# A change to a kernel

A Trainium2 kernel in raw Bass. Each change is traced through the code before it is run; then its result is given, and at the end why.

## The inputs

From the reference program:

~~~python
D_MODEL = 1024
BATCH = 1
SEQ = 512
DEPTH = 1
DEC_BATCH = 8
DEC_SEQ = 4
PAST_LEN = 4096
PAGE_SIZE = 128
CONF_DIM = D_MODEL // 2
CONF_KW = 31
SSM_DINNER = D_MODEL
SSM_HEADDIM = 64
SSM_HEADS = SSM_DINNER // SSM_HEADDIM
SSM_GROUPS = 2
SSM_DSTATE = 128
SSM_KW = 4
SSM_CHUNK = 128
SSM_CONV_DIM = SSM_DINNER + 2 * SSM_GROUPS * SSM_DSTATE
GMLP_DIM = D_MODEL // 2
GMLP_GROUPS = 4
GMLP_CHUNK = 128
D_FF = 2816
FFN_KW = 3
N_BRANCH = 3
EPS = 1e-6
IN_DIM = 2 * CONF_DIM + SSM_DINNER + SSM_CONV_DIM + SSM_HEADS + 2 * GMLP_DIM
kernel_name = "hybrid_conformer_ssd_gmlp_decoder_step"
~~~

The reference program's inputs, by name, type and shape:

~~~text
x_prompt: float32 [1, 512, 1024]
x_sample: float32 [8, 4, 1024]
state_conv_a: float32 [1, 8, 30, 512]
state_ssm: float32 [1, 8, 16, 64, 128]
state_conv_ssm: float32 [1, 8, 3, 1536]
state_conv_ffn: float32 [1, 8, 2, 2816]
norm1_g: float32 [1, 1024]
w_in: float32 [1, 1024, 4624]
w_gate: float32 [1, 1024, 3072]
b_gate: float32 [1, 3072]
conf_conv_w: float32 [1, 31, 512]
conf_conv_b: float32 [1, 512]
conf_ln_g: float32 [1, 512]
conf_ln_b: float32 [1, 512]
conf_w_out: float32 [1, 512, 1024]
ssm_conv_w: float32 [1, 4, 1536]
ssm_conv_b: float32 [1, 1536]
ssm_dt_bias: float32 [1, 16]
ssm_a_log: float32 [1, 16]
ssm_d: float32 [1, 16]
ssm_norm_g: float32 [1, 1024]
ssm_w_out: float32 [1, 1024, 1024]
gmlp_ln_g: float32 [1, 512]
gmlp_ln_b: float32 [1, 512]
gmlp_w_s: float32 [1, 4, 128, 128]
gmlp_b_s: float32 [1, 4, 128]
gmlp_w_out: float32 [1, 512, 1024]
w_o: float32 [1, 1024, 1024]
norm2_g: float32 [1, 1024]
ffn_w_up: float32 [1, 1024, 5632]
ffn_conv_w: float32 [1, 3, 2816]
ffn_conv_b: float32 [1, 2816]
ffn_w_down: float32 [1, 2816, 1024]
final_norm_g: float32 [1024]
~~~

## The kernel

This version passes the check below. Parts that the changes do not touch are left out, as marked.

~~~python
from contextlib import ExitStack
import numpy as np
import concourse.bass as bass
from concourse import mybir
F32 = mybir.dt.float32
F32R = mybir.dt.float32r
ACT = mybir.ActivationFunctionType
ALU = mybir.AluOpType
P = 128
D, SEQ, NB, TS = 1024, 512, 8, 4
SMP = NB * TS
TOK = SEQ + SMP
HALF = TOK // 2
KD = D // P
CONF, CKW = 512, 31
HEADS, HD, STATE, SKW, XBC = 16, 64, 128, 4, 1536
FF, FKW = 2816, 3
NF = FF // P
FFA = 12
FFB = NF - FFA
CH = 128
NCH = SEQ // CH
EPS = 1e-6
SLOTS = 4
WARM = (24, 2, 3, 8)
SAMPLES_AFTER = (0, 0, 0, 1, 1, 2, 2, 2)
H0_BUFS = 4
TAPS_A = (7, 7)
TAPS_V = 6
TAPS_U = (3, 5, 5, 2)
TAPS_X = (5, 4, 5, 2, 3, 2, 2, 3, 3, 3, 1, 0)
TAPS_G2 = 3
GMLP_LOADS = 2 + NB
HEADS_AFTER = (0, 0, 0, 0, 0, 2, 2, 0, 2, 2, 2, 0, 2, 2, 2, 0, 0)
ELEM = KD * P
PHASES = [
# ... lines 37 to 50 left out
    def __init__(self, name, quads, kb, per_block, quad0, pair0):
        self.name, self.quads, self.kb, self.per_block = name, quads, kb, per_block
        self.quad0, self.pair0 = quad0, pair0
        self.pairs_per_quad = 2 // per_block
    def pair(self, i, s):
        if self.per_block == 2:
            return i + self.pair0
        return i * 2 + (self.pair0 + s // 2)
    def acc(self, s):
        return s // 2 if self.per_block == 2 else s % 2
def phases():
    out, q, p = {}, 0, 0
    for name, quads, kb, per_block in PHASES:
        out[name] = Phase(name, quads, kb, per_block, q, p)
        q += quads
        p += quads * (2 // per_block)
    return out
PARAM_BLOCKS = [("norm1_g", KD), ("b_gate", 3 * KD), ("conf_w", 4 * CKW), ("conf_b", 4), ("conf_ln_g", 4),
# ... lines 69 to 75 left out
N_PARAM = _n
def line(k):
    return k - 1 + SEQ + NB * (k - 1 + TS)
def loop(e, lo, hi, body):
    if hi - lo == 1:
        body(lo)
    elif hi > lo:
        with e.Fori(lo, hi) as i:
            body(i)
def wait(e, sem, value):
    if isinstance(value, int) and value <= 0:
        return
    e.wait_ge(sem, value)
def pick(t, j):
    if isinstance(j, int):
        return t[:, j]
    v = t[:, bass.ds(j, 1)]
    names = "abcdef"[:len(v.shape) - 2]
    return v.rearrange(f"p o {' '.join(names)} -> p (o {names[0]}) {' '.join(names[1:])}")
def build(nc, ins, outs):
    ph = phases()
    order = [x[0] for x in PHASES]
    with ExitStack() as ctx:
        def sb(name, shape, dt=F32):
            return ctx.enter_context(nc.sbuf_tensor(name, shape, dt))
        sems = {}
        def sem(name):
            if name not in sems:
                sems[name] = ctx.enter_context(nc.semaphore(name))
            return sems[name]
# ... lines 106 to 131 left out
        with ExitStack() as early:
            part0, part1, part2 = (early.enter_context(nc.sbuf_tensor(f"part{n}", [P, 8 * TOK], F32))
# ... lines 134 to 165 left out
        def param(name, j):
            if isinstance(j, int):
                return params[:, PARAM_AT[name] + j:PARAM_AT[name] + j + 1]
            return params[:, bass.ds(j + PARAM_AT[name], 1)]
        def T(r, n=TOK):
            return temps[:, r, 0:n]
        def head_decay(h):
            return T(2 + h % 4, SEQ)
        dt_rows = temps[0:HEADS, 5, 0:TOK]
        def norm_block(j):
            return T((4, 5, 2, 3)[j % 4])
        accs = ctx.enter_context(nc.psum_tensor("accs", [P, 2, 2, 512], F32))
        misc = ctx.enter_context(nc.psum_tensor("misc", [P, 4, 512], F32))
        stat = misc[:, 0:2, 0:HALF]
        def acc(a):
            return accs[:, a, :, 0:HALF]
        def halves(ap):
            return ap.rearrange("p (h n) -> p h n", h=2)
        def acc_pieces(a):
            return [accs[:, a, 0, 0:HALF], accs[:, a, 1, 0:SEQ - HALF],
                    accs[:, a, 1, SEQ - HALF:HALF].rearrange("p (b t) -> p b t", b=NB)]
        def samples(ln, start, k):
            return ln[:, start:start + NB * (k - 1 + TS)].rearrange("p (b t) -> p b t", b=NB)
        def acc_tails(a, k):
            n = k - 1
            v = accs[:, a, 1, SEQ - HALF - n:HALF - n + TS] if n < TS else None
            return v.rearrange("p (g t) -> p g t", t=TS)[:, :, 0:n]
        def line_pieces(ln, k):
            return [ln[:, k - 1:k - 1 + HALF], ln[:, k - 1 + HALF:k - 1 + SEQ],
                    samples(ln, k - 1 + SEQ, k)[:, :, k - 1:]]
        def conv_pieces(cv, k):
            return [cv[:, 0:HALF], cv[:, HALF:SEQ], samples(cv, SEQ, k)[:, :, k - 1:]]
# ... lines 198 to 218 left out
        def load_quad(sp, p, i):
            for s in range(SLOTS):
                src, j = w_src(p.name, i, s)
                n = p.kb[s] * P
                wait(sp, w_lo[s], i + p.quad0)
                ap = src[j] if isinstance(j, int) else src[bass.ds(j, 1)].rearrange("o p n -> (o p) n")
                sp.dma_start(w_raw[:, s, 0:n], ap).then_inc(w_landed[s], 16)
        def load_phase(sp, name, first=0):
            p = ph[name]
            loop(sp, first, p.quads, lambda i: load_quad(sp, p, i))
        def split_hi(act, p, i, s):
            n = p.kb[s] * P
            act.wait_ge(w_landed[s], i * 16 + (p.quad0 + 1) * 16)
            act.activation(w_split[:, s, 0, 0:n], w_raw[:, s, 0:n], ACT.Copy).then_inc(w_hi[s], 1)
        def split_lo(e, p, i, s):
            n = p.kb[s] * P
            e.wait_ge(w_hi[s], i + (p.quad0 + 1))
            e.tensor_tensor(w_split[:, s, 1, 0:n], w_raw[:, s, 0:n], w_split[:, s, 0, 0:n].bitcast(F32),
                               ALU.subtract).then_inc(w_lo[s], 1)
        def head_groups():
            out, h = [], 0
            for n in HEADS_AFTER:
                out.append(range(h, h + n))
                h += n
            assert h == HEADS
            return out
        def sample_groups():
            out, b = [], 0
            for n in SAMPLES_AFTER:
                out.append(range(b, b + n))
                b += n
            assert b == NB
            return out
# ... lines 252 to 261 left out
        def after(p):
            at = order.index(p.name)
            return (ph[order[at + 1]], 0) if at + 1 < len(order) else None
        def act_phase(act, name, evac, unroll=False, between=None):
            p = ph[name]
            if unroll:
                for i in range(p.quads - 1):
                    act_quad(act, p, i, (p, i + 1), evac, between)
            else:
                loop(act, 0, p.quads - 1, lambda i: act_quad(act, p, i, (p, i + 1), evac, between))
            act_quad(act, p, p.quads - 1, after(p), evac, between)
# ... lines 273 to 291 left out
        def pe_phase(pe, name, rhs, ready=None):
            p = ph[name]
            if ready is not None:
                pe_quad(pe, p, 0, rhs, ready)
            loop(pe, 0 if ready is None else 1, p.quads, lambda i: pe_quad(pe, p, i, rhs))
        def tokens(half):
            return slice(half * HALF, (half + 1) * HALF)
        def h_rhs(s, k, part, half):
            return h_split[:, k, part, tokens(half)]
        def gmlp_at(k):
            return k, 4 + k
        def conf_at(k):
            return 8 + k, 12 + k
        def ssm_at(k):
            return 16 + k, k
        def mixed_at(k):
            return (8 + k, 12 + k) if k < 4 else (k - 4, k)
        def parts_of(at):
            return lambda j: (branch[:, at(j)[0]], branch[:, at(j)[1]])
        def h_parts(j):
            return h_split[:, j, 0], h_split[:, j, 1]
        def nth(name):
            return ("n1", "gl", "cf", "ns", "n2", "nf").index(name) + 1
        def branch_rhs(at):
            return lambda s, k, part, half: branch[:, at(k)[part], tokens(half)]
        def merge_rhs(at):
            return lambda s, k, part, half: (h_rhs if s % 2 == 0 else branch_rhs(at))(s, k, part, half)
        def down_rhs(kb):
            return lambda s, k, part, half: branch[:, 12 * part + kb * (s % 2) + k, tokens(half)]
        def sum_bank(b, g):
            return (0, 3, 1)[(2 * b + g) % 3]
        def decayed(e, b, g):
            hv = h0[b % H0_BUFS][:, g * 512:(g + 1) * 512].rearrange("p (h d) -> p h d", h=8)
            last = T(5, 512).rearrange("p (h i) -> p h i", h=HEADS)[:, g * 8:(g + 1) * 8, TS * b + TS - 1:TS * b + TS]
            return e.tensor_tensor(hv, hv, last.to_broadcast([P, 8, HD]), ALU.mult)
# ... lines 327 to 369 left out
            def load_h0(b):
                sp.dma_start(h0[b % H0_BUFS], ins["state_ssm"][b]).then_inc(sem(f"h0_landed{b % H0_BUFS}"), 16)
# ... lines 372 to 408 left out
                def quad(i, ahead):
                    for r in range(2):
                        work(i, r)
                        if ahead is not None:
                            split_lo(pool, ahead[0], ahead[1], 2 * r)
                            split_lo(pool, ahead[0], ahead[1], 2 * r + 1)
                loop(pool, 0, p.quads - 1, lambda i: quad(i, (p, i + 1)))
                quad(p.quads - 1, after(p))
            def nothing(i, r):
                pass
            def history(hist, f, par, k, conv, taps, done):
                wait(pool, conv, f * taps - taps)
                pool.tensor_copy(samples(temps[:, par], k - 1 + SEQ, k)[:, :, 0:k - 1], pick(hist, f)).then_inc(done, 1)
            def tails(tail, f, par, k, done):
                n = k - 1
                dst = pick(tail, f)
                pool.tensor_copy(dst[:, 0:n], temps[:, par, SEQ:SEQ + n]).then_inc(done, 1)
                pool.tensor_copy(dst[:, n:].rearrange("p (b t) -> p b t", b=NB),
                                 samples(temps[:, par], n + SEQ, k)[:, :, TS:]).then_inc(done, 1)
            pool.memset(eps[:, :], EPS).then_inc(sem("eps_set"), 1)
            pool.memset(temps[0:64, 5, 0:TOK], 0.0).then_inc(sem("rows_zero"), 1)
            pool.memset(line_a[:, :, 0:CKW - 1], 0.0).then_inc(sem("zeros_a"), 1)
            def lo_odd(name, dst):
                for j in range(1, KD, 2):
                    pool.wait_ge(sem(name + "_hi"), j + 1)
                    hi, lo = dst(j)
                    pool.tensor_tensor(lo, norm_block(j), hi.bitcast(F32), ALU.subtract).then_inc(sem(name + "_lo_odd"), 1)
            split_lo(pool, ph["A"], 0, 0)
            split_lo(pool, ph["A"], 0, 1)
            lo_odd("n1", h_parts)
            split_lo(pool, ph["A"], 0, 2)
            split_lo(pool, ph["A"], 0, 3)
            pool.wait_ge(acc_free[1], 4)
            pool.memset(temps[:, 0:2, 0:SKW - 1], 0.0).then_inc(sem("zeros_x"), 1)
            def merge(name):
                p = ph[name]
                def work(i, r):
                    j = i * 2 + r
                    pool.wait_ge(acc_free[0], p.pair(i, 2 * r) + 1)
                    pool.wait_ge(acc_free[1], p.pair(i, 2 * r) + 1)
                    pool.tensor_tensor(T(2), T(r), T(2), ALU.mult).then_inc(sem("gated"), 1)
                    pool.wait_ge(sem("gated"), j + 1)
                    pool.tensor_tensor(pick(mixed, j), pick(mixed, j), T(2), ALU.add).then_inc(sem("merged"), 1)
                pool_phase(name, work)
            for s in range(SLOTS):
                split_lo(pool, ph["G0"], 0, s)
            def decay_states(b):
                if b == 0:
                    pool.wait_ge(sem("s_exp"), 2)
                pool.wait_ge(sem("s_off"), b + 1)
                decayed(pool, b, 0).then_inc(sem("h0_decayed"), 1)
            p = ph["Z"]
            for i in range(p.quads):
                for s in range(SLOTS):
                    q, j = (p, i + 1) if i + 1 < p.quads else after(p)
                    split_lo(pool, q, j, s)
                    for b in sample_groups()[4 * i + s]:
                        decay_states(b)
            pool.wait_ge(sem("stored_h"), 16)
            lo_odd("ssm", parts_of(ssm_at))
            merge("G1")
            pool_phase("WO", nothing)
            lo_odd("n2", h_parts)
            pool.memset(temps[:, 0:2, 0:FKW - 1], 0.0).then_inc(sem("zeros_f"), 1)
            history(hist_f, 0, 0, FKW, sem("f_conv"), FKW, sem("f_hist"))
            history(hist_f, 1, 1, FKW, sem("f_conv"), FKW, sem("f_hist"))
            def up(name, f0):
                p = ph[name]
                def work(i, r):
                    f = i * 2 + (f0 + r)
                    pool.wait_ge(acc_free[0], p.pair(i, 2 * r) + 1)
                    tails(tail_f, f, r, FKW, sem("tail_f"))
                    if not (isinstance(f, int) and f + 2 >= NF):
                        history(hist_f, i * 2 + (f0 + r + 2), r, FKW, sem("f_conv"), FKW, sem("f_hist"))
                pool_phase(name, work)
            up("U1", 0)
            pool_phase("D1", nothing)
            up("U2", FFA)
            pool_phase("D2", nothing)
        @block.scalar
        def _(act):
            def hi_blocks(name, n, src, dst):
                for j in range(n):
                    act.wait_ge(sem(name + "_f32"), j + 1)
                    act.activation(dst(j), src(j), ACT.Copy).then_inc(sem(name + "_hi"), 1)
            def sqrt_table():
                act.activation(rms_scratch[:, 0:1], eps[:, 0:1], ACT.Sqrt)
            def root(name, width):
                act.wait_ge(sem("rms_sum"), nth(name))
                act.activation(rms[:, 0], misc[:, 3, 0:6], ACT.Sqrt, bias=eps[:, 0:1], scale=1.0 / width)\
                    .then_inc(sem("rms_root"), 1)
            act.wait_ge(sem("eps_set"), 1)
            sqrt_table()
            for j in range(KD):
                act.wait_ge(sem(f"x_landed{j}"), 16)
                if j >= 2:
                    act.wait_ge(sem("n1_added"), max(j - 2, 1))
                act.activation(T(j % 2), xbc[:, j], ACT.Square).then_inc(sem("n1_sq"), 1)
            root("n1", D)
            split_hi(act, ph["A"], 0, 0)
            split_hi(act, ph["A"], 0, 1)
            hi_blocks("n1", KD, norm_block, lambda j: h_split[:, j, 0])
            split_hi(act, ph["A"], 0, 2)
            split_hi(act, ph["A"], 0, 3)
            def evac_a(i, s):
                if s % 2 == 0:
                    wait(act, acc_free[1], 2 * i + s // 2 - 1)
                    act.activation(halves(T(s // 2)), acc(0), ACT.Sigmoid).then_inc(acc_free[0], 1)
            act_phase(act, "A", evac_a, unroll=True)
            def evac_vu(i, s):
                a = s % 2
                act.activation(halves((v_sb if i == 0 else u_sb)[:, s]), acc(a), ACT.Gelu_apprx_tanh)\
                    .then_inc(acc_free[a], 1)
            act_phase(act, "VU", evac_vu, unroll=True)
            def to_line(a, r, k):
                for n, (src, dst) in enumerate(zip(acc_pieces(a), line_pieces(temps[:, r], k))):
                    ins_ = act.activation(dst, src, ACT.Copy)
                ins_.then_inc(acc_free[a], 1)
            def silu_x(j):
                cv = temps[:, 2 + j % 2]
                act.wait_ge(sem("x_conv"), (SKW - 1) * (j + 1))
                act.activation(xbc[:, j, 0:SEQ], cv[:, 0:SEQ], ACT.Silu, bias=param("ssm_b", j))
                act.activation(xbc[:, j, SEQ:TOK].rearrange("p (b t) -> p b t", b=NB),
                               conv_pieces(cv, SKW)[2], ACT.Silu, bias=param("ssm_b", j)).then_inc(sem("xbc_done"), 1)
            def evac_x(i, s):
                b = 4 * i + s
                wait(act, sem("x_conv"), (SKW - 1) * (b - 1))
                if b < 2:
                    act.wait_ge(acc_free[1], 4)
                act.activation(tail_x[:, b].rearrange("p (g t) -> p g t", g=NB + 1), acc_tails(s % 2, SKW), ACT.Copy)\
                    .then_inc(sem("tail_x"), 1)
                act.activation(samples(temps[:, s % 2], SKW - 1 + SEQ, SKW)[:, :, 0:SKW - 1], hist_x[:, b], ACT.Copy)
                to_line(s % 2, s % 2, SKW)
                act.wait_ge(acc_free[s % 2], ph["X"].pair(i, s) + 1)
                if b < 2:
                    act.wait_ge(sem("zeros_x"), 1)
                n = line(SKW) - SKW + 1
                act.activation(T(2 + s % 2, n), temps[:, s % 2, 0:n], ACT.Copy, scale=param("ssm_w", b * SKW))\
                    .then_inc(sem("x_first"), 1)
            def beside_x(i, s):
                b = 4 * i + s
                if b >= 1:
                    silu_x(b - 1)
                if b == 1:
                    root("gl", CONF)
                if b == 2:
                    act.wait_ge(sem("dt_sum"), 1)
                    act.activation(dt_rows[:, 0:SEQ], misc[0:HEADS, 2], ACT.Copy)
                    act.activation(dt_rows[:, SEQ:TOK], misc[0:HEADS, 1, 0:SMP], ACT.Copy).then_inc(sem("dt_rows"), 1)
                if b == 5:
                    act.wait_ge(sem("dt_abs"), 1)
                    act.activation(small[:, EXPN], small[:, ABS], ACT.Exp, scale=-1.0).then_inc(sem("dt_exp"), 1)
                    act.activation(bias_rows[:, 1], bias_rows[:, 1], ACT.Exp).then_inc(sem("dt_exp"), 1)
                if b == 6:
                    for c in range(NCH):
                        act.wait_ge(sem("v_turned"), c + 1)
                        act.activation(vnat[:, c], misc[:, c], ACT.Copy).then_inc(sem("vnat"), 1)
                if b == 8:
                    act.wait_ge(sem("v_turned"), NCH + 1)
                    act.activation(vnat[0:SMP, NCH], misc[0:SMP, 0], ACT.Copy).then_inc(sem("vnat"), 1)
                if b >= 10:
                    gmlp_hi(2 * (b - 10))
                    gmlp_hi(2 * (b - 10) + 1)
            def gmlp_hi(g):
                act.wait_ge(sem("gm_f32"), g + 1)
                act.activation(branch[:, gmlp_at(g)[0]], u_sb[:, g], ACT.Copy).then_inc(sem("gm_hi"), 1)
            act.wait_ge(sem("hist_landed"), 32)
            act_phase(act, "X", evac_x, unroll=True, between=beside_x)
            silu_x(11)
            def evac_branch(name, g, n0):
                def evac(i, s):
                    j = i * 2 + s // 2
                    if s % 2 == 0:
                        if g == 2:
                            wait(act, acc_free[1], ph["G2"].pair0 + j - 1 if j >= 2 else 0)
                        else:
                            wait(act, sem("merged"), j + (n0 - 1))
                        act.activation(halves(T(s // 2)), acc(0), ACT.Sigmoid,
                                       bias=param("b_gate", i * 2 + (8 * g + s // 2))).then_inc(acc_free[0], 1)
                    elif g == 1:
                        wait(act, sem("merged"), j + n0)
                        act.activation(halves(T(2)), acc(1), ACT.Copy).then_inc(acc_free[1], 1)
                return evac
            def beside_g2(i, s):
                if (i, s) == (0, 2):
                    act.wait_ge(sem("to_end_arg"), 2)
                    act.activation(small[:, TO_END], small[:, TO_END], ACT.Exp).then_inc(sem("dec_exp"), 1)
                    act.activation(small[:, DECAY, 0:NCH * HEADS], small[:, TOTAL, 0:NCH * HEADS], ACT.Exp)\
                        .then_inc(sem("dec_exp"), 1)
                if (i, s) == (0, 2):
                    act.wait_ge(sem("a_turned"), 1)
                    act.activation(a_split[0:HEADS, 0:SEQ], misc[0:HEADS, 2], ACT.Copy)
                    act.activation(a_split[0:HEADS, SEQ:TOK], misc[0:HEADS, 3, 256:256 + SMP], ACT.Copy)\
                        .then_inc(sem("a_hi"), 1)
                if (i, s) == (2, 0):
                    root("cf", CONF)
                if (i, s) in ((2, 2), (2, 3)):
                    for j in (2 * s - 4, 2 * s - 3):
                        act.wait_ge(sem("cf_scaled"), j + 1)
                        act.wait_ge(sem("stored_a"), 16 * 8)
                        act.activation(ca[:, j], ca[:, j], ACT.Silu, bias=param("conf_ln_b", j))\
                            .then_inc(sem("cf_f32"), 1)
                        act.wait_ge(sem("cf_f32"), j + 1)
                        act.activation(branch[:, conf_at(j)[0]], ca[:, j], ACT.Copy).then_inc(sem("cf_hi"), 1)
                if i == 3:
                    act.wait_ge(sem("cf_lo"), 4)
                    act.wait_ge(sem("xb_turned"), s + 1)
                    act.activation(bnat[:, s], misc[:, 2, 0:2 * STATE], ACT.Copy).then_inc(sem("bnat"), 1)
            act.wait_ge(sem("xbc_done"), 12)
            p = ph["G2"]
            ev = evac_branch("G2", 2, 0)
            for i in range(p.quads):
                act_quad(act, p, i, (p, i + 1) if i + 1 < p.quads else after(p), ev, beside_g2)
            groups = head_groups()
            def beside_g0(i, s):
                for h in groups[4 * i + s]:
                    act.wait_ge(sem("diff"), h + 1)
                    act.activation(head_decay(h), head_decay(h), ACT.Exp).then_inc(sem("pair_decay"), 1)
                    if h >= 4:
                        act.wait_ge(sem("y_head"), h - 3)
                    act.activation(c_dec[h % 4], misc[:, h % 2], ACT.Exp).then_inc(sem("a_exp"), 1)
            ev = evac_branch("G0", 0, 0)
            p = ph["G0"]
            for i in range(p.quads):
                act_quad(act, p, i, (p, i + 1) if i + 1 < p.quads else after(p), ev, beside_g0)
            act.wait_ge(sem("merged"), 8)
            def evac_z(i, s):
                b = 4 * i + s
                wait(act, sem("yz"), b - 1)
                act.activation(halves(T(s % 2)), acc(s % 2), ACT.Silu).then_inc(acc_free[s % 2], 1)
            def beside_z(i, s):
                if (i, s) == (0, 1):
                    act.wait_ge(sem("xb_turned"), NCH + 1)
                    act.activation(b_stack[0:32], misc[0:SMP, 2, 0:2 * STATE], ACT.Copy)
                    act.activation(b_stack[32:64], misc[0:SMP, 2, 0:2 * STATE], ACT.Copy).then_inc(sem("bnat"), 1)
                if (i, s) == (0, 2):
                    act.wait_ge(sem("s_diff"), 1)
                    act.activation(temps[0:SMP, 4, 0:512], temps[0:SMP, 4, 0:512], ACT.Exp).then_inc(sem("s_exp"), 1)
                    act.activation(T(5, 512), misc[:, 0], ACT.Exp).then_inc(sem("s_exp"), 1)
                    act.wait_ge(sem("xw"), NCH + 1)
                    act.activation(xw_stack[0:32], xw_s, ACT.Copy)
                    act.activation(xw_stack[64:96], xw_s, ACT.Copy).then_inc(sem("xw_hi"), 1)
            act_phase(act, "Z", evac_z, unroll=True, between=beside_z)
            sqrt_table()
            root("ns", D)
            hi_blocks("ssm", KD, norm_block, lambda j: branch[:, ssm_at(j)[0]])
            ev = evac_branch("G1", 1, 8)
            p = ph["G1"]
            act_quad(act, p, 0, (p, 1), ev)
            loop(act, 1, 3, lambda i: act_quad(act, p, i, (p, i + 1), ev))
            def merged_hi(blocks):
                for j in blocks:
                    act.wait_ge(sem("merged"), 9 + j)
                    act.activation(branch[:, mixed_at(j)[0]], mixed[:, j], ACT.Copy).then_inc(sem("mx_hi"), 1)
            merged_hi(range(4))
            act_quad(act, p, 3, after(p), ev)
            merged_hi(range(4, KD))
            act_phase(act, "WO", lambda i, s: None, unroll=True)
            sqrt_table()
            root("n2", D)
            hi_blocks("n2", KD, norm_block, lambda j: h_split[:, j, 0])
            def up(name, f0):
                p = ph[name]
                def quad(i, ahead):
                    for r in range(2):
                        f = i * 2 + (f0 + r)
                        s = 2 * r
                        act.wait_ge(acc_full[0], p.pair(i, s) + 1)
                        wait(act, sem("f_conv"), i * (2 * FKW) + FKW * (f0 + r - 1))
                        wait(act, sem("tail_f"), i * 4 + 2 * (f0 + r - 1))
                        to_line(0, r, FKW)
                        split_hi(act, ahead[0], ahead[1], s)
                        act.wait_ge(sem("f_conv"), i * (2 * FKW) + FKW * (f0 + r + 1))
                        act.activation(T(2 + r, SEQ + NB * (FKW - 1 + TS)), T(2 + r, SEQ + NB * (FKW - 1 + TS)),
                                       ACT.Silu, bias=param("ffn_b", f)).then_inc(sem("f_silu"), 1)
                        act.wait_ge(acc_full[1], p.pair(i, s) + 1)
                        split_hi(act, ahead[0], ahead[1], s + 1)
                        act.wait_ge(acc_free[1], p.pair(i, s) + 1)
                        act.activation(pick(branch, i * 2 + r), T(4 + r), ACT.Copy).then_inc(sem("f_hi"), 1)
                if f0 == 0:
                    act.wait_ge(sem("zeros_f"), 1)
                    quad(0, (p, 1))
                    loop(act, 1, p.quads - 1, lambda i: quad(i, (p, i + 1)))
                else:
                    loop(act, 0, p.quads - 1, lambda i: quad(i, (p, i + 1)))
                quad(p.quads - 1, after(p))
            up("U1", 0)
            act_phase(act, "D1", lambda i, s: None)
            up("U2", FFA)
            act_phase(act, "D2", lambda i, s: None)
            sqrt_table()
            root("nf", D)
        @block.tensor
        def _(pe):
            def channel_sum(src, done):
                for half in range(2):
                    mm = pe.matmul(misc[:, half, 0:HALF], ones, src[:, tokens(half)], start=True, stop=True)
                mm.then_inc(done, 1)
            groups = [(h * HALF + o, n) for h in range(2) for o, n in ((0, P), (P, P), (HALF - P, HALF - 2 * P))]
            def token_sum(src):
                for c, (t0, _) in enumerate(groups):
                    mm = pe.matmul(misc[:, 3, c:c + 1], src[:, t0:t0 + P], ones[:, 0:1], start=True, stop=True)
                mm.then_inc(sem("rms_sum"), 1)
            def keep_warm(n):
                for _ in range(n):
                    pe.matmul(misc[:, 2, 0:P], ones, ident, start=True, stop=True)
            def spread_rms(name):
                pe.wait_ge(sem("rms_inverse"), nth(name))
                for c, (t0, n) in enumerate(groups):
                    at = t0 % HALF + P - n
                    mm = pe.matmul(misc[:, c // 3, at:at + n], rms[:, 1, c:c + 1].to_broadcast([P, P]),
                                   ident[:, P - n:P], start=True, stop=True)
                mm.then_inc(sem("rms_spread"), 1)
            def lo_ready(name, slots=(0,)):
                def ready(s, k):
                    if s == slots[0]:
                        pe.wait_ge(sem(name + ("_lo", "_lo_odd")[k % 2]), k // 2 + 1)
                return ready
            def in_order(name, slots):
                def ready(s, k):
                    if s in slots:
                        pe.wait_ge(sem(name), k + 1 + slots[s])
                return ready
            pe.wait_ge(sem("consts_landed"), 16)
            keep_warm(WARM[0])
            pe.wait_ge(sem("n1_added"), KD - 1)
            token_sum(T(2))
            keep_warm(WARM[1])
            spread_rms("n1")
            keep_warm(WARM[2])
            p = ph["A"]
            pe_quad(pe, p, 0, h_rhs, lo_ready("n1"))
            pe_quad(pe, p, 1, h_rhs)
            def turn_dt():
                pe.wait_ge(sem("dt_rows"), 1)
                for c in range(NCH):
                    pe.transpose(misc[:, 2, c * HEADS:(c + 1) * HEADS], dt_rows[:, c * CH:(c + 1) * CH],
                                 ident[0:HEADS, 0:HEADS])
                pe.transpose(misc[0:SMP, 2, NCH * HEADS:(NCH + 1) * HEADS], dt_rows[:, SEQ:TOK],
                             ident[0:HEADS, 0:HEADS]).then_inc(sem("dt_raw"), 1)
            def turn_vn():
                pe.wait_ge(sem("vn_done"), 4)
                for c in range(NCH):
                    if c == 2:
                        pe.wait_ge(sem("dt_read"), 1)
                    for j in range(4):
                        mm = pe.transpose(misc[:, c, j * P:(j + 1) * P], v_sb[:, j, c * CH:(c + 1) * CH], ident)
                    mm.then_inc(sem("v_turned"), 1)
            def turn_vn_samples():
                pe.wait_ge(sem("vnat"), 1)
                for j in range(4):
                    mm = pe.transpose(misc[0:SMP, 0, j * P:(j + 1) * P], v_sb[:, j, SEQ:TOK], ident)
                mm.then_inc(sem("v_turned"), 1)
            def mix_tokens(pieces):
                pe.wait_ge(sem("vnat"), NCH + 1)
                pe.wait_ge(sem("ws_masked"), 2)
                for g in pieces:
                    b0 = 2 * (g % 2)
                    if g >= 2:
                        pe.wait_ge(sem("mix_read"), g - 1)
                    for c in range(NCH):
                        pe.matmul(misc[:, b0, c * CH:(c + 1) * CH], vnat[:, c, g * P:(g + 1) * P], ws_t[:, g],
                                  start=True, stop=True)
                    pe.matmul(misc[:, b0 + 1, 0:SMP], vnat[0:SMP, NCH, g * P:(g + 1) * P], ws_s[:, g],
                              start=True, stop=True).then_inc(sem("mix"), 1)
            n4 = NCH * HEADS
            def cumulate():
                pe.wait_ge(sem("adt"), 1)
                pe.wait_ge(sem("mix_read"), 4)
                pe.matmul(misc[:, 3, 0:n4], tri, small[:, ADT, 0:n4], start=True, stop=True)
                pe.matmul(misc[0:SMP, 3, n4:n4 + HEADS], mask_s[:, 0], small[0:SMP, ADT, n4:n4 + HEADS],
                          start=True, stop=True)
                pe.matmul(misc[:, 3, 80:80 + n4], ones, small[:, ADT, 0:n4], start=True, stop=True)
                pe.matmul(misc[0:SMP, 3, 80 + n4:160], mask_s[:, 1], small[0:SMP, ADT, n4:n4 + HEADS],
                          start=True, stop=True).then_inc(sem("cum"), 1)
            def turn_rows():
                pe.wait_ge(sem("to_end_arg"), 2)
                for c in range(NCH):
                    pe.transpose(misc[0:HEADS, 2, c * CH:(c + 1) * CH], small[:, A_CUM, c * HEADS:(c + 1) * HEADS],
                                 ident)
                pe.transpose(misc[0:HEADS, 3, 256:256 + SMP], small[0:SMP, A_CUM, n4:n4 + HEADS],
                             ident[0:SMP, 0:SMP]).then_inc(sem("a_turned"), 1)
            def turn_xb(c):
                if c == 0:
                    pe.wait_ge(sem("cf_scaled"), 4)
                    pe.wait_ge(sem("a_rows"), 1)
                elif c < NCH:
                    pe.wait_ge(sem("xdt"), 2 * c)
                    pe.wait_ge(sem("bnat"), c)
                rows, cols = (P, slice(c * CH, (c + 1) * CH)) if c < NCH else (SMP, slice(SEQ, TOK))
                for j in range(KD):
                    pe.transpose(misc[0:rows, j // 4, (j % 4) * P:(j % 4 + 1) * P], xbc[:, j, cols], ident)
                for g in range(2):
                    mm = pe.transpose(misc[0:rows, 2, g * P:(g + 1) * P], xbc[:, 8 + g, cols], ident)
                mm.then_inc(sem("xb_turned"), 1)
            def chunk_sum(c):
                if c == 0:
                    pe.wait_ge(sem("xdt"), 2 * NCH)
                    pe.wait_ge(sem("bnat"), NCH)
                pe.wait_ge(sem("xw"), c + 1)
                for g in range(2):
                    b0 = 2 * (c % 2) + g
                    if c >= 2:
                        pe.wait_ge(sem("chunk_state"), 2 * (c - 2) + g + 1)
                    pe.matmul(misc[:, b0], bnat[:, c, g * STATE:(g + 1) * STATE], xw[:, c % 2, g * 512:(g + 1) * 512],
                              start=True, stop=True).then_inc(sem("chunk_sum"), 1)
            def cb_products():
                for g in range(2):
                    pe.wait_ge(sem("chunk_state"), 4 + 1 + g)
                    for c in range(NCH):
                        cols = slice(c * CH, (c + 1) * CH)
                        mm = pe.matmul(misc[:, g, cols], xbc[:, 8 + g, cols], xbc[:, 10 + g, cols],
                                       start=True, stop=True)
                    mm.then_inc(sem("cb"), 1)
            def spread(h):
                if h == 0:
                    pe.wait_ge(sem("cbm"), 2)
                if h >= 2:
                    pe.wait_ge(sem("a_exp"), h - 1)
                pe.matmul(misc[:, h % 2], head_of[0:48, h:h + 1].to_broadcast([48, P]), a_split[0:48, 0:SEQ],
                          start=True, stop=True).then_inc(sem("a_spread"), 1)
            def y_pair(h0):
                b0, pair = 2 + (h0 // 2) % 2, (h0, h0 + 1)
                if h0 == 0:
                    pe.wait_ge(sem("chunk_state"), 2 * NCH)
                if h0 >= 4:
                    pe.wait_ge(sem("y_sum"), h0 // 2 - 1)
                pe.wait_ge(sem("mix_head"), h0 + 2)
                pe.wait_ge(sem("c_decayed"), h0 + 2)
                for c in range(NCH):
                    cols = slice(c * CH, (c + 1) * CH)
                    for h in pair:
                        rows = slice((h % 2) * HD, (h % 2 + 1) * HD)
                        mm = pe.matmul(misc[rows, b0, cols], xdt[:, c, h * HD:(h + 1) * HD],
                                       head_decay(h)[:, cols], start=True, stop=(c == 0))
                    if c:
                        for h in pair:
                            rows = slice((h % 2) * HD, (h % 2 + 1) * HD)
                            mm = pe.matmul(misc[rows, b0, cols], h_chunk[:, c - 1, h * HD:(h + 1) * HD],
                                           c_dec[h % 4][:, cols], start=False, stop=True)
                            if c == NCH - 1:
                                mm.then_inc(sem("y_head"), 1)
            def project_dt():
                pe.wait_ge(sem("dt_w"), 1)
                for k in range(KD):
                    for n, (wp, xp) in enumerate(((0, 0), (0, 1), (1, 0))):
                        for bank, cols in ((2, slice(0, SEQ)), (1, slice(SEQ, TOK))):
                            mm = pe.matmul(misc[0:HEADS, bank, 0:cols.stop - cols.start], w_dt_split[:, wp, k],
                                           h_split[:, k, xp, cols],
                                           start=(k == 0 and n == 0), stop=(k == KD - 1 and n == 2))
                mm.then_inc(sem("dt_sum"), 1)
            def beside_u(s):
                if s == 1:
                    pe.wait_ge(sem("gl_sum"), 1)
                    channel_sum(T(4), sem("gl_mean"))
            pe_quad(pe, ph["VU"], 0, h_rhs)
            pe_quad(pe, ph["VU"], 1, h_rhs, between=beside_u)
            def beside_x(i):
                def between(s):
                    if (i, s) == (0, 0):
                        pe.wait_ge(sem("gl_sq"), 1)
                        token_sum(T(4))
                    if (i, s) == (0, 1):
                        project_dt()
                    if (i, s) == (0, 3):
                        pe.wait_ge(sem("dt_rows"), 1)
                        spread_rms("gl")
                    if (i, s) == (1, 0):
                        turn_dt()
                    if (i, s) == (1, 2):
                        turn_vn()
                    if (i, s) == (2, 0):
                        turn_vn_samples()
                    if i == 2 and s in (1, 2):
                        mix_tokens((0, 1) if s == 1 else (2, 3))
                    if (i, s) == (2, 3):
                        cumulate()
                return between
            for i in range(ph["X"].quads):
                pe_quad(pe, ph["X"], i, h_rhs, between=beside_x(i))
            def beside_g2(i):
                def between(s):
                    if (i, s) == (0, 1):
                        turn_rows()
                    if (i, s) == (1, 2):
                        pe.wait_ge(sem("cf_sum"), 1)
                        channel_sum(T(4), sem("cf_mean"))
                    if (i, s) == (2, 0):
                        pe.wait_ge(sem("a_rows"), 1)
                        pe.wait_ge(sem("cf_sq"), 1)
                        token_sum(T(4))
                    if (i, s) == (2, 1):
                        spread_rms("cf")
                    if i == 3:
                        turn_xb(s)
                return between
            p = ph["G2"]
            rhs = merge_rhs(gmlp_at)
            for i in range(p.quads):
                pe_quad(pe, p, i, rhs, in_order("gm_lo", {1: 0}) if i == 0 else None, beside_g2(i))
            heads = head_groups()
            def beside_g0(i):
                def between(s):
                    if i == 0:
                        chunk_sum(s)
                    if (i, s) == (1, 0):
                        cb_products()
                    k = 4 * i + s
                    for h in heads[k - 2] if k >= 2 else ():
                        if h % 2 == 0:
                            y_pair(h)
                    for h in heads[k]:
                        spread(h)
                return between
            p = ph["G0"]
            rhs = merge_rhs(conf_at)
            for i in range(p.quads):
                pe_quad(pe, p, i, rhs, in_order("cf_lo", {1: 0}) if i == 0 else None, beside_g0(i))
            def turn_samples():
                pe.wait_ge(sem("a_exp"), HEADS)
                pe.wait_ge(sem("y_sum"), 8)
                turn_xb(NCH)
                for g in range(2):
                    mm = pe.matmul(misc[0:SMP, 3, g * SMP:(g + 1) * SMP], xbc[:, 8 + g, SEQ:TOK],
                                   xbc[:, 10 + g, SEQ:TOK], start=True, stop=True)
                mm.then_inc(sem("cb"), 1)
            def spread_samples():
                pe.wait_ge(sem("xdt"), 2 * NCH + 2)
                for h in range(HEADS):
                    mm = pe.matmul(misc[:, 0, h * SMP:(h + 1) * SMP], head_of[0:48, h:h + 1].to_broadcast([48, P]),
                                   a_split[0:48, SEQ:TOK], start=True, stop=True)
                mm.then_inc(sem("s_spread"), 1)
            def y_new_tokens():
                pe.wait_ge(sem("s_mix"), 1)
                pe.wait_ge(sem("b_masked"), 1)
                for h in range(HEADS):
                    rows = slice((h % 2) * HD, (h % 2 + 1) * HD)
                    mm = pe.matmul(misc[rows, 2, 256 + (h // 2) * SMP:256 + (h // 2 + 1) * SMP], xdt_s[:, h * HD:(h + 1) * HD],
                                   temps[0:SMP, 4, h * SMP:(h + 1) * SMP], start=True, stop=True)
                mm.then_inc(sem("s_diag"), 1)
            def sample_state(b):
                if b == 0:
                    pe.wait_ge(sem("cbm"), 3)
                    pe.wait_ge(sem("xw_split"), 1)
                pe.wait_ge(sem(f"h0_landed{b % H0_BUFS}"), 16 * (b // H0_BUFS + 1))
                for j in range(KD):
                    g = j // 4
                    mm = pe.matmul(misc[:, 2, j * SMP + TS * b:j * SMP + TS * b + TS],
                                   h0[b % H0_BUFS][:, j * P:(j + 1) * P],
                                   xbc[:, 10 + g, SEQ + TS * b:SEQ + TS * b + TS], start=True, stop=True)
                mm.then_inc(sem("s_off"), 1)
                pe.wait_ge(sem("b_masked"), b + 1)
                for g in range(2):
                    if 2 * b + g >= 3:
                        pe.wait_ge(sem("h0_new"), 2 * b + g - 2)
                    else:
                        pe.wait_ge(sem("s_exp"), 2)
                    pe.matmul(misc[:, sum_bank(b, g)], b_alone[:, b % 2, g * STATE:(g + 1) * STATE],
                              xw_stack[:, g * 512:(g + 1) * 512],
                              start=True, stop=True).then_inc(sem("s_sum"), 1)
            def beside_z(i):
                def between(s):
                    if (i, s) == (0, 0):
                        for h in heads[14]:
                            if h % 2 == 0:
                                y_pair(h)
                    if (i, s) == (0, 1):
                        turn_samples()
                    if (i, s) == (0, 2):
                        spread_samples()
                    if (i, s) == (0, 3):
                        y_new_tokens()
                    for b in sample_groups()[4 * i + s]:
                        sample_state(b)
                return between
            for i in range(ph["Z"].quads):
                pe_quad(pe, ph["Z"], i, h_rhs, between=beside_z(i))
            def norm_ssm(s):
                if s == 0:
                    pe.wait_ge(sem("yz_sq"), 1)
                    token_sum(T(2))
                    keep_warm(WARM[1])
                    spread_rms("ns")
                    keep_warm(WARM[2])
            pe_quad(pe, ph["G1"], 0, merge_rhs(ssm_at), lo_ready("ssm", (1,)), norm_ssm)
            loop(pe, 1, ph["G1"].quads, lambda i: pe_quad(pe, ph["G1"], i, merge_rhs(ssm_at)))
            pe_phase(pe, "WO", branch_rhs(mixed_at), in_order("mx_lo", {0: 0}))
            keep_warm(WARM[3])
            pe.wait_ge(sem("x2_sq"), 1)
            token_sum(T(5))
            keep_warm(WARM[1])
            spread_rms("n2")
            keep_warm(WARM[2])
            pe_phase(pe, "U1", h_rhs, lo_ready("n2"))
            pe_phase(pe, "D1", down_rhs(FFA // 2), in_order("f_lo", {0: 0, 1: FFA // 2}))
            pe_phase(pe, "U2", h_rhs)
            pe_phase(pe, "D2", down_rhs(FFB // 2), in_order("f_lo", {0: FFA, 1: FFA + FFB // 2}))
            keep_warm(WARM[3])
            pe.wait_ge(sem("x3_sq"), 1)
            token_sum(T(5))
            keep_warm(WARM[1])
            spread_rms("nf")
        @block.vector
        def _(dve):
            chained = [0]
            def link(ins_):
                chained[0] += 1
                ins_.then_inc(sem("dve_chain"), 1)
                dve.wait_ge(sem("dve_chain"), chained[0])
            def operand(name, n, produce, tmp, lo):
                for j in range(n + 1):
                    if j < n:
                        if j >= 4:
                            dve.wait_ge(sem(name + ("_lo", "_lo_odd")[j % 2]), j // 2 - 1)
                        produce(j).then_inc(sem(name + "_f32"), 1)
                    if j % 2:
                        i = j - 1
                        dve.wait_ge(sem(name + "_hi"), i + 1)
                        hi, dst = lo(i)
                        dve.tensor_tensor(dst, tmp(i), hi.bitcast(F32), ALU.subtract).then_inc(sem(name + "_lo"), 1)
            def inverse(name):
                dve.wait_ge(sem("rms_root"), nth(name))
                dve.reciprocal(rms[:, 1], rms[:, 0]).then_inc(sem("rms_inverse"), 1)
            def rstd(name):
                inverse(name)
                dve.wait_ge(sem("rms_spread"), nth(name))
# ... lines 1035 to 1043 left out
            def scaled(name):
                return lambda j: dve.scalar_tensor_tensor(out=halves(norm_block(j)), in0=halves(xbc[:, j]),
                                                          scalar=param(name, j), in1=stat, op0=ALU.mult, op1=ALU.mult)
# ... lines 1047 to 1052 left out
            def lo(name, i, s):
                split_lo(dve, ph[name], i, s)
            order_next = {"A": ("VU", 0), "VU": ("X", 0), "X": ("G2", 0)}
            def lo_ahead(name, i, s):
                if i + 1 < ph[name].quads:
                    lo(name, i + 1, s)
                else:
                    lo(*order_next[name], s)
# ... lines 1061 to 1116 left out
            def mask_mixes():
                dve.wait_ge(sem("gmlp_landed"), 16 * GMLP_LOADS)
                dve.tensor_tensor(ws_t, ws_t, tri.unsqueeze(1).to_broadcast([P, 4, CH]), ALU.mult)\
                    .then_inc(sem("ws_masked"), 1)
                dve.tensor_tensor(ws_s, ws_s, mask_s[:, 0].unsqueeze(1).to_broadcast([SMP, 4, SMP]), ALU.mult)\
                    .then_inc(sem("ws_masked"), 1)
# ... lines 1123 to 1134 left out
            def four_sum(src, done):
                link(dve.tensor_tensor(T(4), src[:, 0], src[:, 1], ALU.add))
                link(dve.tensor_tensor(T(4), T(4), src[:, 2], ALU.add))
                dve.tensor_tensor(T(4), T(4), src[:, 3], ALU.add).then_inc(done, 1)
# ... lines 1139 to 1151 left out
            def scale(src, name, gain, done):
                dve.wait_ge(sem("rms_spread"), nth(name))
                for j in range(4):
                    dve.scalar_tensor_tensor(out=halves(src[:, j]), in0=halves(src[:, j]), scalar=param(gain, j),
                                             in1=stat, op0=ALU.mult, op1=ALU.mult).then_inc(done, 1)
            def sm(q):
                return small[:, q]
            def by_head(ap):
                return ap.rearrange("p (c h) -> p c h", h=HEADS)
# ... lines 1161 to 1193 left out
            def gmlp_lo(g):
                dve.wait_ge(sem("gm_hi"), g + 1)
                dve.tensor_tensor(branch[:, gmlp_at(g)[1]], u_sb[:, g], branch[:, gmlp_at(g)[0]].bitcast(F32),
                                  ALU.subtract).then_inc(sem("gm_lo"), 1)
# ... lines 1198 to 1223 left out
            def split_rows():
                dve.wait_ge(sem("a_hi"), 1)
                dve.tensor_tensor(a_split[32:48, 0:SEQ], misc[0:HEADS, 2], a_split[0:HEADS, 0:SEQ].bitcast(F32),
                                  ALU.subtract)
                dve.tensor_tensor(a_split[32:48, SEQ:TOK], misc[0:HEADS, 3, 256:256 + SMP],
                                  a_split[0:HEADS, SEQ:TOK].bitcast(F32),
                                  ALU.subtract).then_inc(sem("a_rows"), 1)
# ... lines 1231 to 1270 left out
            def merge_first(j):
                p = ph["G2"]
                dve.wait_ge(acc_free[0], p.pair0 + j + 1)
                dve.wait_ge(acc_full[1], p.pair0 + j + 1)
                if j == 0:
                    dve.wait_ge(sem("v_turned"), NCH + 1)
                    dve.wait_ge(sem("stored_v"), 16)
                dve.tensor_tensor(halves(mixed[:, j]), acc(1), halves(T(j % 2)), ALU.mult).then_inc(acc_free[1], 1)
            def g2_slot(i, s):
                if s % 2:
                    merge_first(2 * i + s // 2)
                if i + 1 < ph["G2"].quads:
                    lo("G2", i + 1, s)
# ... lines 1284 to 1305 left out
            def conf_lo(j):
                dve.wait_ge(sem("cf_hi"), j + 1)
                dve.tensor_tensor(branch[:, conf_at(j)[1]], ca[:, j], branch[:, conf_at(j)[0]].bitcast(F32),
                                  ALU.subtract).then_inc(sem("cf_lo"), 1)
# ... lines 1310 to 1323 left out
            def x_to_end(c):
                dve.wait_ge(sem("xdt"), 2 * (c + 1))
                if 2 <= c < NCH:
                    dve.wait_ge(sem("chunk_sum"), 2 * (c - 1))
                rows, dst, src = (P, xw[:, c % 2], xdt[:, c]) if c < NCH else (SMP, xw_s, xdt_s)
                dve.tensor_tensor(dst.rearrange("p (h d) -> p h d", h=HEADS), src.rearrange("p (h d) -> p h d", h=HEADS),
                                  small[0:rows, TO_END, c * HEADS:(c + 1) * HEADS].unsqueeze(2)
                                  .to_broadcast([rows, HEADS, HD]), ALU.mult).then_inc(sem("xw"), 1)
# ... lines 1332 to 1351 left out
            def merge_second(j):
                p = ph["G0"]
                dve.wait_ge(acc_free[0], p.pair0 + j + 1)
                dve.wait_ge(acc_full[1], p.pair0 + j + 1)
                dve.tensor_tensor(halves(T(j % 2)), acc(1), halves(T(j % 2)), ALU.mult).then_inc(acc_free[1], 1)
                dve.wait_ge(acc_free[1], p.pair0 + j + 1)
                dve.tensor_tensor(mixed[:, j], mixed[:, j], T(j % 2), ALU.add).then_inc(sem("merged"), 1)
            def g0_slot(k):
                i, s = divmod(k, SLOTS)
                if s % 2:
                    merge_second(2 * i + s // 2)
                lo(*(("G0", i + 1) if i + 1 < ph["G0"].quads else ("Z", 0)), s)
# ... lines 1364 to 1374 left out
            def diffs(h):
                dve.wait_ge(sem("a_spread"), h + 1)
                if h >= 4:
                    dve.wait_ge(sem("y_head"), h - 3)
                for c in range(NCH):
                    cols = slice(c * CH, (c + 1) * CH)
                    ins_ = dve.tensor_scalar(head_decay(h)[:, cols], misc[:, h % 2, cols],
                                             small[:, A_CUM, c * HEADS + h:c * HEADS + h + 1], 0.0,
                                             ALU.subtract, ALU.min)
                ins_.then_inc(sem("diff"), 1)
            def mix_head(h):
                dve.wait_ge(sem("pair_decay"), h + 1)
                dve.tensor_tensor(head_decay(h), head_decay(h), cbm[:, h // 8], ALU.mult).then_inc(sem("mix_head"), 1)
                dve.wait_ge(sem("a_exp"), h + 1)
                dve.tensor_tensor(c_dec[h % 4], c_dec[h % 4], xbc[:, 10 + h // 8, 0:SEQ], ALU.mult)\
                    .then_inc(sem("c_decayed"), 1)
            def y_sum(j):
                dve.wait_ge(sem("y_head"), 2 * j + 2)
                dve.scalar_tensor_tensor(out=xbc[:, j, 0:SEQ], in0=xbc[:, j, 0:SEQ], scalar=param("ssm_d", j),
                                         in1=misc[:, 2 + j % 2], op0=ALU.mult, op1=ALU.add)\
                    .then_inc(sem("y_sum"), 1)
            def y_sums(k):
                for h in head_groups()[k - 2]:
                    if h % 2:
                        y_sum(h // 2)
# ... lines 1400 to 1417 left out
            def b_masked(b):
                dve.tensor_scalar(b_alone[:, b % 2], b_stack[:, :].bitcast(F32), sample_of[:, b:b + 1], None, ALU.mult)\
                    .then_inc(sem("b_masked"), 1)
# ... lines 1421 to 1569 left out
def tiles(w, rows=None):
    k, n = w.shape
    return np.ascontiguousarray(w.reshape(k // P, P, n // P, P).transpose(2, 1, 0, 3).reshape(n // P, P, k))
def channels(a):
    lead = a.shape[:-1]
    v = a.reshape(*lead, a.shape[-1] // P, P)
    return np.ascontiguousarray(np.moveaxis(np.moveaxis(v, -1, 0), -1, 1))
def kernel(**inputs):
# ... lines 1578 to 1588 left out
    def halves_of(w):
        t = tiles(w)
        return np.ascontiguousarray(t.reshape(KD, P, 2, w.shape[0] // 2).transpose(0, 2, 1, 3)
                                    .reshape(2 * KD, P, w.shape[0] // 2))
# ... lines 1593 to 1636 left out
    ins = {k: nc.dram_tensor(f"in_{k}", v.shape, F32, kind="ExternalInput").ap() for k, v in arrays.items()}
    outs = {k: nc.dram_tensor(f"out_{k}", v, F32, kind="ExternalOutput").ap() for k, v in shapes.items()}
# ... lines 1639 to 1641 left out
    def rows(t):
        v = np.moveaxis(np.moveaxis(t, 0, -1), 0, -2)
        return v.reshape(*v.shape[:-2], -1)
# ... lines 1645 to 1647 left out
    def state(t):
        return t.reshape(*t.shape[:-2], STATE, HEADS, HD).transpose(0, 2, 3, 1)
# ... lines 1650 to 1658 left out
~~~

## The check

Each version is built for the chip and then run in the instruction-level simulator with its race detector on. The run must end, and the outputs must be finite and agree with the reference within bounds. A version can fail by a data race, a semaphore race, a deadlock, NaN or inf, wrong values, a read of memory that it has not written, or a refusal by the build. The simulator fills memory that was never written with NaN and refuses most reads of bytes that still belong to an earlier tile. The race detector takes semaphore waits and drains, with what follows from them, as order. Queue order serves between TensorE's matmuls and transposes, except in the row-tile case below; on another engine it does not order a compute instruction's write after an earlier compute instruction's read, whatever the distance. It also counts as data races, when nothing orders them, two engines on one PSUM bank and 32-partition quadrant, reads included; two matmuls from different row tiles of one tiling mode into one bank and quadrant; and two Pool instructions in which different Q7 cores both read or both write the same 16 partitions, the cores being counted from each operand's start partition. A wait on an engine's compute instruction covers its earlier compute instructions. Most reads of SBUF or PSUM bytes last written under another tensor's name are refused, padding included.

## Change 1, to the kernel above

~~~diff
--- before.py
+++ after.py
@@ -622,11 +622,13 @@
             groups = head_groups()
             def beside_g0(i, s):
                 for h in groups[4 * i + s]:
-                    act.wait_ge(sem("diff"), h + 1)
-                    act.activation(head_decay(h), head_decay(h), ACT.Exp).then_inc(sem("pair_decay"), 1)
+                    act.wait_ge(sem("a_spread"), h + 1)
                     if h >= 4:
                         act.wait_ge(sem("y_head"), h - 3)
                     act.activation(c_dec[h % 4], misc[:, h % 2], ACT.Exp).then_inc(sem("a_exp"), 1)
+                for h in groups[4 * i + s]:
+                    act.wait_ge(sem("diff"), h + 1)
+                    act.activation(head_decay(h), head_decay(h), ACT.Exp).then_inc(sem("pair_decay"), 1)
             ev = evac_branch("G0", 0, 0)
             p = ph["G0"]
             for i in range(p.quads):
@@ -825,6 +827,7 @@
                     pe.wait_ge(sem("cbm"), 2)
                 if h >= 2:
                     pe.wait_ge(sem("a_exp"), h - 1)
+                    pe.wait_ge(sem("diff"), h - 1)
                 pe.matmul(misc[:, h % 2], head_of[0:48, h:h + 1].to_broadcast([48, P]), a_split[0:48, 0:SEQ],
                           start=True, stop=True).then_inc(sem("a_spread"), 1)
             def y_pair(h0):
~~~

### Trace

1. The diff, hunk by hunk.
- Hunk 1, ScalarE `beside_g0`: the single loop over a head group becomes two. The first waits on `a_spread >= h+1` (and `y_head >= h-3` for h >= 4), reads PSUM `misc[:, h % 2]`, writes `c_dec[h % 4]` and increments `a_exp`. The second waits on `diff >= h+1`, runs the in-place Exp on `head_decay(h)` and increments `pair_decay`. The `diff` wait no longer stands in front of the PSUM read.
- Hunk 2, TensorE `spread(h)`: adds `pe.wait_ge(sem("diff"), h - 1)` for h >= 2, before the matmul into `misc[:, h % 2]`.

2. Shapes and groups. `misc` is `[P, 4, 512]` fp32, so `misc[:, n]` is 2 KiB per partition, one whole bank, over all four quadrants. `HEADS_AFTER` gives heads (0,1) at k=5, (2,3) at k=6, (4,5) at k=8, (6,7) at k=9, (8,9) at k=10, (10,11) at k=12 and (14,15) at k=14. Even heads use bank 0 of `misc`, odd heads bank 1.

3. Accesses to `misc[:, h % 2]` for head h.
- PE writes it in `spread(h)`, then `.then_inc(sem("a_spread"), 1)`.
- DVE reads it in `diffs(h)`: `dve.wait_ge(sem("a_spread"), h + 1)`, four `tensor_scalar(head_decay(h)[:, cols], misc[:, h % 2, cols], ...)`, the last incrementing `diff`.
- ACT reads it in `act.activation(c_dec[h % 4], misc[:, h % 2], ACT.Exp)`.

In the old code ACT passed `diff >= h+1` before its read, so all four DVE reads of the bank had finished.

4. Write against reads. Is the PE write ordered with both readers? ACT's read of head h waits for `a_spread >= h+1`, which follows the matmul. For the overwrite by head h+2: `spread(2)` waits `a_exp >= 1` and `diff >= 1`, the ACT and DVE reads of head 0. `spread(15)` waits for 14 on both, which is head 13, the earlier user of bank 1. The added wait supplies the order that `a_exp` used to imply.

5. Read against read, first trip. Are ACT's and DVE's reads of head 0 ordered? At k=5, h=0, ACT waits only `a_spread >= 1`, since h < 4 skips `y_head`. DVE's `diffs(0)` waits on the same `a_spread >= 1`. One increment releases both onto bank 0, partitions 0 to 127.
- DVE before ACT needs ACT to have seen `diff >= 1` or a later VectorE compute increment, directly or through another engine. The `diff` wait now comes in the second loop, after both c_dec activations. ACT's other waits in `act_quad` (partly left out) are not printed in full. The printed G0 ones are `merged`, `w_landed` and the accumulator semaphores.
- ACT before DVE needs DVE to wait on `a_exp >= 1` or a later ScalarE compute increment ahead of `diffs(0)`, directly or through another engine. The only printed DVE wait on `a_exp` is in `mix_head(h)`, after `pair_decay >= h+1`, which needs `diff >= h+1`. So `mix_head(0)` must follow `diffs(0)` on DVE. In the passing code `a_exp` 1 came after `diff` 1, so any such wait ahead of `diffs(0)` would have deadlocked.
- An indirect path through PE does not exist on the printed lines: PE first sees `diff >= 1` in `spread(2)` at k=6, after which it signals `a_spread` 3, while ACT's read for h=0 needs only `a_spread` 1.

The Trainium skill, PSUM — Partial Sum Buffer, states that a ScalarE read together with a VectorE read on one bank and quadrant raises the collision error, same bytes or not. The check counts this pairing as a data race, reads included. The suspicion stands.

6. Later trips. For h=1, ACT waits `a_spread >= 2` and reads bank 1 unordered with `diffs(1)`. For h=8, ACT has seen `diff >= 8` (head 7) from the previous group's second loop and waits `y_head >= 5` and `a_spread >= 9`, none of which covers `diffs(8)`. For h=15 it has seen `diff >= 14`, head 13. The conflict repeats on every head.

7. SBUF buffers. `c_dec[h % 4]` is still written behind `y_head >= h-3`, which follows PE's read for head h-4 and, through `c_decayed`, DVE's multiply. The Exp on `head_decay(h)` keeps its `diff >= h+1` wait, and `diffs(h)` itself waited on `y_head`. Both remain ordered.

8. Deadlock? `spread(2)` needs `diff >= 1`, which needs only `a_spread >= 1` from k=5. The old `a_exp >= h-1` wait already implied `diff >= h-1`, so PE blocks no longer than before. ACT at k=8 waits `y_head >= 1` and `2` before `pair_decay` 5; `y_pair(0)` is issued at PE's k=7 and needs `pair_decay` 2, given at k=5. At k=9 it needs `y_head` 3 and 4 from `y_pair(2)` at k=8, which needs `pair_decay` 4 from k=6. The DVE call order is left out; the printed lines form no cycle.

9. Semaphores. `a_exp`, `pair_decay` and `diff` each keep one incrementing engine and 16 increments in head order, so `turn_samples` waiting `a_exp >= HEADS` is still met.

10. Weighing. Counts, PE overwrites and SBUF reuse close. The unordered ScalarE and VectorE reads of `misc[:, h % 2]` lack an ordering edge on every schedule and are met first at head 0, bank 0. The forecast is a data race by PSUM bank conflict.

Verdict before the run: it fails with a data race (chance of passing: 4 in 100).

### Result

The version failed with a data race.

~~~text
PsumBankConflict: PSUM bank conflict (core 0): Activation READ(misc) and the earlier DVE READ(misc) both use PSUM bank 4, partitions 0-31, and nothing orders them: the earlier instruction is DVE instruction #403 and engine Activation is only synchronized with DVE instructions through #398.
Prior Instruction I-8738 : DVE TensorScalarPtr out=[dt.float32@temps_set+1536:[[3456, 128], [1, 128]]] in=[dt.float32@misc_set+384:[[2048, 128], [1, 128]], dt.float32@small_set+768:[[960, 128], [1, 1]], 0] op0=AluOpType.subtract reverse0=False op1=AluOpType.min reverse1=False apply_transpose=False is_tensor_scalar_addr=False is_scalar_tensor_tensor=False is_tensor_tensor_scan=False negate_second_output=False  update:S[diff]++1
Current Instruction I-1499 : ACT Activation wait:S[a_spread]>=1 out=[dt.float32@ca_set:[[2176, 128], [1, 512]]] in=[dt.float32@misc_set:[[2048, 128], [1, 512]], 0, 1, 0] func=ActivationFunctionType.Exp  update:S[a_exp]++1
~~~

## Trying a fix

Step 5 found this: Activation I-1499, released by `a_spread` 1, and DVE #403 of `diffs(0)` both read `misc` bank 4, Activation having seen DVE only through #398. `diffs(h)` needs `a_exp >= h + 1`; restoring ACT's `diff` wait would undo the early reads.

~~~diff
--- before.py
+++ after.py
@@ -1378,4 +1378,5 @@
             def diffs(h):
                 dve.wait_ge(sem("a_spread"), h + 1)
+                dve.wait_ge(sem("a_exp"), h + 1)
                 if h >= 4:
                     dve.wait_ge(sem("y_head"), h - 3)
~~~

Each ScalarE bank read now precedes the VectorE read of that head, and `spread(h + 2)` waits for both. No count changes. For a pair, ACT can finish both `a_exp` increments without the new `diff` values, since `spread(h + 1)` needs only the previous pair's. The main risk is a deadlock if the left-out DVE order puts `diffs` ahead of a merge or weight split that ACT needs first; the printed dependencies reach back to earlier slots, so this is unlikely. Chance of passing: 88 in 100.

The patched version passed the check.

The run confirms the build, a finished simulation without a race or deadlock, and correct outputs; it was not run on a chip. The patch cures the fault: for each head ScalarE reads the bank, then VectorE. The early `c_dec` activations stay; `diffs(h)` can no longer start before ScalarE's read. VectorE's `a_spread` wait is now redundant. The forecast's deadlock estimate guessed at the left-out VectorE order; the run met none.

## Why change 1 failed

The rule, from the check: two engines on one PSUM bank and quadrant need an order, reads included. The Trainium skill, PSUM — Partial Sum Buffer, agrees: overlapping ScalarE and VectorE reads raise a collision error and mostly return wrong data, so a chip would be harmed whenever the two overlap (not run). Before the change, `act.wait_ge(sem("diff"), h + 1)` ahead of both activations protected these reads.

The trace in hindsight. Step 5 decided it. One slip in step 2: the list puts "(10,11) at k=12 and (14,15) at k=14", dropping heads (12,13), which `HEADS_AFTER` places at k=13. A smaller slip in step 5: it lists the accumulator semaphores among the printed G0 waits of ScalarE, but for G0 the printed `evac_branch` only increments `acc_free[0]` and waits on `merged`; any accumulator wait would be in the left-out `act_quad`. Step 5 rested partly on the left-out `act_quad` and VectorE call order; the message settles that doubt. Step 8 also leaned on that order. The failing run does not settle deadlock freedom; the patched version, which adds one more VectorE wait to the same code, ran to the end. Step 6's repeats on later heads were not reached by the failing run, and the patched version's `a_exp` wait covers all heads.

To carry over. When a wait in front of a ScalarE or VectorE read of PSUM is swapped for a wait on the producing matmul, list the other engines' accesses to that bank and quadrant, reads included, and check that each is still ordered with this read, directly or through other waits.
